# A change to a kernel

A Trainium2 kernel in raw Bass. Each change is traced through the code before it is run; then its result is given, and at the end why.

## The inputs

From the reference program:

~~~python
D_MODEL = 1024
BATCH = 1
SEQ = 256
DEPTH = 1
PLE_DIM = 256
EPS = 1e-6
SSD_HEADS = 16
SSD_HEAD_DIM = 64
SSD_INNER = SSD_HEADS * SSD_HEAD_DIM
SSD_GROUPS = 2
SSD_STATE = 64
SSD_CONV = 4
SSD_CHUNK = 128
SSD_CONV_CH = SSD_INNER + 2 * SSD_GROUPS * SSD_STATE
ATT_HEADS = 16
ATT_HEAD_DIM = 64
ATT_INNER = ATT_HEADS * ATT_HEAD_DIM
MOBA_BLOCK = 256
MOBA_TOPK = 3
MOBA_QCHUNK = 16
ROPE_THETA = 10000.0
IN_SPLITS = (SSD_INNER, SSD_CONV_CH, SSD_HEADS, ATT_INNER, ATT_INNER, ATT_INNER, D_MODEL, D_MODEL)
IN_WIDTH = 7440
N_GROUPS = 4
EXPERTS_PER_GROUP = 8
TOPK_IN_GROUP = 2
D_EXPERT = 256
CHUNK = 64
HEAD_SIZE = 64
D_RWKV = D_MODEL
N_RWKV_HEADS = D_RWKV // HEAD_SIZE
D_CONV = D_MODEL
CONV_WIDTH = 31
D_DECAY_LORA = 64
D_AAA_LORA = 64
D_GATE_LORA = 128
D_FF = 4 * D_MODEL
N_BRANCHES = 2
RMS_EPS = 1e-6
LN_EPS = 1e-5
GN_EPS = 64e-5
DECAY_OFFSET = 0.5
COL_RKV = 3 * D_RWKV
COL_GLU = 2 * D_CONV
COL_GATE = N_BRANCHES * D_MODEL
_drawn_inputs = setup_inputs
def setup_inputs(seed=0):
    out = dict(first_inputs(seed))
    for name, value in second_inputs(seed + 1).items():
        if name != "x":
            out[name + "_2"] = value
    return out
def setup_inputs(seed=0):
    import zlib
    import numpy as np
    out = dict(_drawn_inputs(seed))
    spreads = {}
    factors = {'b_router_group': 8.0,
     'b_router_expert': 3.037,
     'ple_norm_w': 5.988,
     'b_gate_2': 3.402,
     'aaa_a0_2': 4.016,
     'k_k_2': 47.617,
     'k_a_2': 3.591,
     'ln_x_g_2': 4.08,
     'ln_x_b_2': 8.0,
     'conv_b_2': 4.31,
     'conv_ln_g_2': 3.192,
     'conv_ln_b_2': 8.0,
     'norm_ff_g_2': 3.181}
    for name, (base, spread) in spreads.items():
        noise = np.random.default_rng([zlib.crc32(name.encode()), seed]).standard_normal(out[name].shape)
        drawn = base * np.exp(spread * noise) if base else spread * noise
        out[name] = __import__('jax').numpy.asarray(drawn.astype(out[name].dtype))
    for name, factor in factors.items():
        out[name] = (out[name] * factor).astype(out[name].dtype)
    return out
~~~

## The kernel

This version passes the check below. Parts that the changes do not touch are left out, as marked.

~~~python
import math
from contextlib import ExitStack
import numpy as np
import concourse.bass as bass
from concourse import mybir
F32 = mybir.dt.float32
F32R = mybir.dt.float32r
I32 = mybir.dt.int32
ALU = mybir.AluOpType
ACT = mybir.ActivationFunctionType
AX = mybir.AxisListType
ds = bass.ds
P = 128
SEQ = 256
NT = SEQ // P
D = 1024
KC = D // P
EPS = 1e-6
IN_W = 7440
IN_TW = 496
IN_T = IN_W // IN_TW
IN2_W = 7168
TW = 512
QF = 2 * TW
RING = 4
MOE_RING = 12
PROJ_RING = 6
C_Z, C_XBC, C_DT, C_Q, C_K, C_V, C_GS, C_GA = 0, 1024, 2304, 2320, 3344, 4368, 5392, 6416
NH, DH = 16, 64
# ... lines 30 to 32 left out
Q_IN = 0
# ... lines 34 to 36 left out
Q_MOE = Q_OUT + 8
N_EXP = 32
DE = 256
Q_PLE = Q_MOE + 6 * N_EXP
# ... lines 41 to 48 left out
CONST = {}
def constants():
    i = np.arange(P)
    parts = []
    def put(name, a):
        at = sum(x.shape[1] for x in parts)
        CONST[name] = (at, at + a.shape[1])
        parts.append(np.ascontiguousarray(a, dtype=np.float32))
# ... lines 57 to 79 left out
    return np.concatenate(parts, axis=1)
constants()
N_CONST = max(b for _, b in CONST.values())
class Order:
    def __init__(self, eng, sem):
        self.eng, self.sem, self.base, self.n = eng, sem, 0, 0
    def mark(self, ins):
        ins.then_inc(self.sem, 1)
        self.n += 1
    def settle(self):
        self.eng.wait_ge(self.sem, self.base + self.n)
    def step(self, ins):
        self.mark(ins)
        self.settle()
    def body(self, start, i, per):
        self.base, self.n = start + i * per, 0
    def after(self, start, times, per):
        assert self.n == per, (self.n, per)
        self.base, self.n = start + times * per, 0
    def count(self):
        return self.base + self.n
class Again:
    def __init__(self, sem, before):
        self.sem, self.before = sem, before
    def at(self, n):
        return self.sem, self.before + n
# ... lines 106 to 118 left out
    LOW_DONE.append(sum(split_by_vector(m) == split_by_vector(_n) for m in range(_n + 1)))
def at_turn(counts, n, i, per):
    if not per:
# ... lines 122 to 129 stand in the diff
        def sb(name, shape, dt=F32):
            return ctx.enter_context(nc.sbuf_tensor(name, shape, dt))
        def sem(name):
# ... lines 133 to 136 left out
        const = sb("const", [P, N_CONST])
        cols = sb("cols", [P, len(NORMS), KC])
        mul = sb("mul", [P, 3, KC])
        xres = sb("xres", [P, NT, D])
        t0h = sb("t0h", [P, KC, SEQ], F32R)
# ... lines 142 to 149 stand in the diff
        def con(name):
            a, b = CONST[name]
            return const[:, a:b]
        ident = con("ident")
        def carve(at, *shape):
            n = int(np.prod(shape))
            assert at + n <= WORK, (at, n)
            v = work[:, at:at + n]
            if len(shape) == 1:
# ... lines 159 to 164 stand in the diff
            if len(shape) == 1:
                return v
            names = "abcd"[:len(shape)]
            return v.rearrange(f"p ({' '.join(names)}) -> p {' '.join(names)}", **dict(zip(names, shape)))
# ... lines 169 to 173 left out
        consts_loaded = sem("consts_loaded")
        x_loaded, early_ready = sem("x_loaded"), sem("early_ready")
        vec_loaded = sem("vec_loaded")
        dve_order = sem("dve_order")
        pool_order = sem("pool_order")
        more_raw = proj[:, :, :].rearrange("p t n -> p (t n)")[:, 12232:12232 + (PROJ_RING - RING) * QF]
# ... lines 180 to 183 left out
                return work_raw[:, (s - PROJ_RING) * QF:(s - PROJ_RING + 1) * QF]
            return raw[:, s, :] if s < RING else more_raw[:, (s - RING) * QF:(s - RING + 1) * QF]
        def raw_event(n):
# ... lines 187 to 193 stand in the diff
                eng.wait_ge(lo_by_dve, LOW_DONE[n] + per * i)
            else:
                eng.wait_ge(lo_by_dve if split_by_vector(n) else lo_by_pool, at_turn(LOW_DONE, n, i, per))
        def load(sp, n, pairs, i=0, per=0):
            before = n - (MOE_RING if Q_MOE + RING <= n < Q_PLE else RING)
            if before >= 0:
                wait_low(sp, before, i, per)
            for dst, src in pairs:
                sp.dma_start(dst, src).then_inc(raw_event(n)[0], 16)
        def split_high(act, n, i=0, per=0, width=QF):
            s = n % RING
            full, loaded = raw_event(n)
            act.wait_ge(full, at_turn(RAW_DONE, n, i, per) + loaded)
            wait_from(act, quarter_done, n - RING + 1 + per * i)
            nc.scalar.activation(whi[:, s, 0:width], raw_of(n)[:, 0:width], ACT.Copy).then_inc(hi_ready, 1)
        def split_low(eng, n, i=0, per=0, width=QF):
            s = n % RING
            eng.wait_ge(hi_ready, n + 1 + per * i)
            ins = (nc.vector if split_by_vector(n) else nc.gpsimd).tensor_tensor(
                wlo[:, s, 0:width], raw_of(n)[:, 0:width], whi[:, s, 0:width].bitcast(F32), ALU.subtract)
            ins.then_inc(lo_by_dve if split_by_vector(n) else lo_by_pool, 1)
# ... lines 215 to 218 left out
        def pair_view(buf, n, width):
            return buf[:, n % RING, 0:2 * width].rearrange("p (k n) -> p k n", k=2)
        def wide_quarter(pe, n, q, dst, hi, lo, width=TW, i=0, per=0, begun=False):
            wait_low(pe, n, i, per)
            wh, wl = pair_view(whi, n, width), pair_view(wlo, n, width)
# ... lines 224 to 238 left out
        def load_square(sp, n, w, quarters=range(8), order="(k p) n -> p k n"):
# ... lines 240 to 243 left out
        def square_product(pe, n, hi, lo, waits, turn=None):
            for s, v in waits:
                pe.wait_ge(s, v)
            for c in range(2):
                for q in range(4):
                    if turn is not None and c == 0:
                        pe.wait_ge(*turn.done(2 * q + 2))
                    wide_quarter(pe, n + 4 * c + q, q, bank[2 * c:2 * c + 2], hi, lo)
        class Turn:
            turned = sem("turned")
            high = sem("turned_high")
            low = sem("turned_low")
            index = splits = 0
            def __init__(self, src, gain, hi, lo):
                self.src = src
                self.gain, self.hi, self.lo = gain, hi, lo
                self.banks, self.chunks = Turn.index * (KC // 2), Turn.splits * KC
                Turn.index += 1
                Turn.splits += hi is not None
            def written(self, banks=KC // 2):
                return self.turned, self.banks + banks
            def done(self, chunks=KC):
                return self.low, self.chunks + chunks
            def part(self, k):
                return bank[4 + k // 2][:, (k % 2) * SEQ:(k % 2) * SEQ + SEQ]
            def pe(self, pe, waits, banks=range(KC // 2)):
                for s, v in waits:
                    pe.wait_ge(s, v)
                for b in banks:
                    for kk in range(2):
                        for t in range(NT):
                            at = kk * SEQ + t * P
                            tr = nc.tensor.transpose(bank[4 + b][:, at:at + P], self.src[:, t, (2 * b + kk) * P:(2 * b + kk + 1) * P],
                                                     ident)
                    tr.then_inc(self.turned, 1)
            def act(self, act, used, chunks=range(KC)):
                wait_from(act, quarter_done, used)
                for k in chunks:
                    if k % 2 == 0:
                        act.wait_ge(*self.written(k // 2 + 1))
                    scale = 1.0 if self.gain is None else self.gain[:, k:k + 1]
                    nc.scalar.activation(self.hi[:, k, :], self.part(k), ACT.Copy if self.gain is None else ACT.Identity,
                                         scale=scale).then_inc(self.high, 1)
            def dve(self, dve, chunks=range(KC)):
                for k in chunks:
                    dve.wait_ge(self.high, self.chunks + 2 * (k // 2) + 2)
                    hi = self.hi[:, k, :].bitcast(F32)
                    if self.gain is None:
                        ins = nc.vector.tensor_tensor(self.lo[:, k, :], self.part(k), hi, ALU.subtract)
                    else:
                        ins = nc.vector.scalar_tensor_tensor(out=self.lo[:, k, :], in0=self.part(k),
                                                             scalar=self.gain[:, k:k + 1], in1=hi,
                                                             op0=ALU.mult, op1=ALU.subtract)
                    ins.then_inc(self.low, 1)
        def in_rows(v):
            return v.rearrange("p (f k) -> p f k", k=KC)
        def by_chunk(v):
            return v.rearrange("p (k f) -> p f k", k=KC)
        class RmsNorm:
            squared, mean, root, normed = sem("rms_squared"), sem("rms_mean"), sem("rms_root"), sem("rms_normed")
            index = squares = 0
            def __init__(self, src, xn, stat, parts=1):
                self.src, self.xn, self.stat, self.parts = src, xn, stat, parts
                self.before = RmsNorm.index
                RmsNorm.index += 1
                RmsNorm.squares += NT * parts
                self.all_squared = RmsNorm.squares
            def ready(self, tiles=NT):
                return self.normed, NT * self.before + tiles
            def act_table(self, act):
                nc.scalar.activation(early[:, self.before:self.before + 1],
                                     ident[:, 0:1] if self.before else early[:, 0:1], ACT.Sqrt)
            def act_squares(self, act, part, ready):
                f = slice(part * D // self.parts, (part + 1) * D // self.parts)
                for t in range(NT):
                    act.wait_ge(*ready(t))
                    at = NT * part + t
                    nc.scalar.activation(self.xn[:, t, f], self.src[:, t, f], ACT.Square,
                                         accum_out=self.stat[:, at:at + 1]).then_inc(self.squared, 1)
            def act_root(self, act):
                act.wait_ge(self.mean, self.before + 1)
                nc.scalar.activation(self.stat[:, 0:NT], self.stat[:, 0:NT], ACT.Sqrt).then_inc(self.root, 1)
            def act(self, act, ready):
                self.act_table(act)
                for part in range(self.parts):
# ... lines 329 to 334 stand in the diff
                                                       ALU.add))
                nc.vector.tensor_scalar(self.stat[:, 0:NT], self.stat[:, 0:NT], 1.0 / D, EPS,
# ... lines 337 to 358 stand in the diff
        convT = carve(2048 + 2590, XCH, SEQ)
        xdt = carve(7198, NT, D)
        xdtd = carve(9246, D)
# ... lines 362 to 366 left out
        xs = proj[:, :, C_XBC:C_XBC + D]
        cwT = tiny(8, 50)
        dtb, alog, dsk = tiny(58, 16), tiny(74, 16), tiny(90, 16)
        s_raw, s_neg, s_exp, s_u = (tiny(106 + 32 * j, NT, 16) for j in range(4))
        dt, dA = tiny(234, NT, 16), tiny(266, NT, 16)
        ecum = tiny(298, NT, 16)
        edec = tiny(330, 16)
        acum = dif[:, 0, 0, 0:64].rearrange("p (t a h) -> p t a h", t=NT, a=2)
        rows = carve(13470, P)
        cum = carve(13598, NT, 2, 16)
        xbc_turned, xbc_copied = sem("xbc_turned"), sem("xbc_copied")
        taps_turned, taps_ready = sem("taps_turned"), sem("taps_ready")
        conv_done, conv_active = sem("conv_done"), sem("conv_active")
        x_back, x_split, cb_done = sem("x_back"), sem("x_split"), sem("cb_done")
# ... lines 381 to 390 left out
        turn_y = Turn(y, gain("ssd_norm_w"), t0h, t0l)
# ... lines 392 to 399 left out
        posf = tiny(0, NT)
        amax, asum = tiny(2, 4, 2), tiny(10, 2, 2, 2)
        posi = sb("posi", [P, NT], I32)
        pos_loaded = sem("pos_loaded")
        sin_arg, sin_done = sem("sin_arg"), sem("sin_done")
# ... lines 405 to 407 left out
        turn_att = Turn(yatt, None, t0h, t0l)
        merged = proj[:, :, C_GS:C_GS + D]
        att_merged = sem("att_merged")
        turn_m = Turn(merged, None, t0h, t0l)
        mixed = sem("mixed")
        PAIRS = NH // 2
# ... lines 414 to 442 stand in the diff
                act.dma_start(dst, row(A[name][0], NH)).then_inc(vec_loaded, 16)
# ... lines 444 to 450 stand in the diff
                    split_low(pool, q, j, 4, 2 * IN_TW)
            with pool.Fori(0, (Q_ATT + 4 - Q_SSD) // 4) as j:
                for q in range(4):
# ... lines 454 to 465 left out
            pool.wait_ge(*heads_gated.at(5))
            with pool.Fori(0, (Q_END - ahead) // 4) as j:
                for q in range(4):
# ... lines 469 to 479 stand in the diff
                tile(p)
                for part in between.get(p, ()):
                    part(pe)
                if 9 <= p < 13:
                    pe_sums(pe, p - 9)
                if 10 <= p < 14:
                    pe_diagonal(pe, p - 10)
# ... lines 487 to 500 stand in the diff
                    split_high(act, Q_IN + 4 * p + q, width=2 * IN_TW)
                evac(p - 1)
                for part in between.get(p - 1, ()):
                    part(act)
# ... lines 505 to 510 left out
        def pe_xbc(pe):
            pe.wait_ge(evac_in, NT * XBC_TILES)
            pe.wait_ge(vec_loaded, N_VEC)
            pe.wait_ge(*turn_a.done())
            for b in range(XCH // 2):
                if b == 4:
                    pe.wait_ge(xbc_copied, 1)
                for kk in range(2):
                    for t in range(NT):
                        c = C_XBC + (2 * b + kk) * P
                        tr = nc.tensor.transpose(bank[4 + b % 4][:, kk * SEQ + t * P:kk * SEQ + (t + 1) * P],
# ... lines 522 to 530 stand in the diff
                mm = nc.tensor.matmul(bank[6][:, 32 * t + 16:32 * t + 32], con("ones"), dA[:, t, :],
                                      start=True, stop=True)
# ... lines 533 to 539 stand in the diff
                    for c in range(4):
                        tr = nc.tensor.transpose(bank[4 + 2 * t + h][:, c * P:(c + 1) * P],
                                                 convT[:, 4 * h + c, t * P:(t + 1) * P], ident)
                    tr.then_inc(x_back, 1)
        def pe_cb(pe):
            pe.wait_ge(x_split, 2 * NT)
            nc.tensor.transpose(bank[4][:, 0:P], convT[:, 8, 0:P], ident)
# ... lines 547 to 551 left out
            mm.then_inc(cb_done, 1)
# ... lines 553 to 582 left out
        def dve_ssd(dve, order):
            dve.wait_ge(vec_loaded, N_VEC)
            dve.wait_ge(evac_in, NT * XBC_TILES)
            order.mark(nc.vector.memset(xbcT[:, :, 0:PAD], 0.0))
            order.step(nc.vector.tensor_tensor(s_raw, proj[:, :, C_DT:C_DT + NH],
                                               dtb.unsqueeze(1).to_broadcast([P, NT, NH]), ALU.add))
            nc.vector.scalar_tensor_tensor(out=s_neg, in0=s_raw, scalar=-1.0, in1=s_raw, op0=ALU.mult,
                                           op1=ALU.min).then_inc(dt_arg, 1)
            for b in range(XCH // 2):
# ... lines 592 to 601 stand in the diff
                    if w == 0:
                        order.mark(nc.vector.tensor_scalar(convT[:, c, :], xbcT[:, c, 0:SEQ], tap, None, ALU.mult))
                    else:
                        ins = nc.vector.scalar_tensor_tensor(out=convT[:, c, :], in0=xbcT[:, c, w:w + SEQ], scalar=tap,
                                                             in1=convT[:, c, :], op0=ALU.mult, op1=ALU.add)
                        if w < 3:
                            order.mark(ins)
                        else:
                            ins.then_inc(conv_done, 1)
# ... lines 611 to 629 left out
            for t in range(NT):
                for h in range(2):
                    dve.wait_ge(x_back, 2 * t + h + 1)
                    src = bank[4 + 2 * t + h]
# ... lines 634 to 638 left out
            dve.wait_ge(cb_done, 1)
# ... lines 640 to 663 left out
            def differences(q):
                for t in range(NT):
                    dve.wait_ge(abc_done, 2 * q + t + 1)
                    wait_from(dve, mt_ready, 2 * (q - 1) + t + 1)
                    for h in range(4):
                        e = 4 * q + h
                        ins = nc.vector.tensor_scalar(dif[:, t, h, :], bank[6 + t][:, h * P:(h + 1) * P],
# ... lines 671 to 673 left out
                    ins.then_inc(dif_ready, 1)
# ... lines 675 to 691 left out
            for t in range(NT):
                nc.vector.tensor_tensor(y[:, t, :], y[:, t, :], proj[:, t, C_Z:C_Z + D], ALU.mult).then_inc(y_gated, 1)
            dve.wait_ge(y_squared, 4)
            nc.vector.tensor_scalar(stat[:, 0:4], stat[:, 0:4], 1.0 / 512, EPS, ALU.mult, ALU.add).then_inc(y_mean, 1)
            dve.wait_ge(y_root, 1)
            order.step(nc.vector.reciprocal(stat[:, 0:4], stat[:, 0:4]))
            for t in range(NT):
                for g in range(2):
                    o = y[:, t, 512 * g:512 * g + 512]
                    nc.vector.tensor_scalar(o, o, stat[:, 2 * t + g:2 * t + g + 1], None, ALU.mult).then_inc(y_normed, 1)
# ... lines 702 to 709 left out
        def act_dt_exp(act):
            act.wait_ge(vec_loaded, N_VEC)
# ... lines 712 to 722 left out
        def act_z(act):
            act.wait_ge(evac_in, NT * Z_TILES)
            for t in range(NT):
                z = proj[:, t, C_Z:C_Z + D]
# ... lines 727 to 736 left out
        def act_squares(act):
            act.wait_ge(y_gated, NT)
            act.wait_ge(diag_done, 8)
            for t in range(NT):
                for g in range(2):
                    nc.scalar.activation(xdt[:, t, 512 * g:512 * g + 512], y[:, t, 512 * g:512 * g + 512], ACT.Square,
                                         accum_out=stat[:, 2 * t + g:2 * t + g + 1]).then_inc(y_squared, 1)
            act.wait_ge(y_mean, 1)
            nc.scalar.activation(stat[:, 0:4], stat[:, 0:4], ACT.Sqrt).then_inc(y_root, 1)
        def act_after_in(act):
            turn_y.act(act, Q_SSD)
            act.wait_ge(evac_in, NT * IN_T)
            for c in (C_GS, C_GA):
                for t in range(NT):
                    g = proj[:, t, c:c + D]
                    nc.scalar.activation(g, g, ACT.Sigmoid).then_inc(gate_active, 1)
            for q in range(4, 8):
                split_high(act, Q_SSD + q)
            for q in range(4):
# ... lines 756 to 761 stand in the diff
            order.settle()
            order.step(nc.vector.tensor_scalar(tr1, ang, 1.0 / TWO_PI, None, ALU.mult))
            order.step(nc.vector.tensor_scalar(tr1, tr1, 12582912.0, None, ALU.add))
# ... lines 765 to 776 left out
        def act_angles(act):
            act.wait_ge(sin_arg, 1)
            nc.scalar.activation(sinb, sinb, ACT.Sin).then_inc(sin_done, 1)
            nc.scalar.activation(cosb, cosb, ACT.Sin).then_inc(sin_done, 1)
        ATT_DVE, ATT_POOL = 14, 22
        def rotate(eng, ops, order, i):
            if isinstance(i, int) and i == 0:
                eng.wait_ge(sin_done, 2)
                eng.wait_ge(evac_in, NT * IN_T)
# ... lines 786 to 789 left out
            for x in range(2):
                for a, c in ((0, C_Q), (1, C_K)):
                    src = proj[:, :, ds(c + P * (2 * i + x), P)].rearrange("p t (h a d) -> p t h a d", h=2, a=2)
                    x1, x2 = src[:, :, :, 0, :], src[:, :, :, 1, :]
# ... lines 794 to 849 left out
        def act_attention(act):
            def copy_qk(i):
                for x in range(2):
                    act.wait_ge(qk_turned, 2 * i + x + 1)
                    nc.scalar.copy(qkT[x].rearrange("p a s -> p (a s)"), bank[6 + x][:, :]).then_inc(qk_copied, 1)
            def step(i, more=True):
                for z in range(4):
# ... lines 857 to 861 left out
                    nc.scalar.activation(sc[z][:, P:384], sc[z][:, P:384], ACT.Exp, bias=amax[:, z, 1:2],
                                         scale=DH ** -0.5, accum_out=asum[:, x, 1, h:h + 1]).then_inc(exped, 1)
                for z in range(4):
                    act.wait_ge(p_turned, 4 * i + z + 1)
                    nc.scalar.copy(pT[z], bank[2 + z][:, 0:384]).then_inc(p_copied, 1)
# ... lines 867 to 987 left out
        def gu_loads(sp, n, e, q, u=0, per=0):
# ... lines 989 to 994 left out
        def down_load(sp, n, e, c, u=0, per=0):
# ... lines 996 to 1020 left out
        def router_loads(act):
# ... lines 1022 to 1030 left out
            act.dma_start(fnw, row(A["final_norm_w"], D)).then_inc(emb_loaded.sem, 16)
        def act_router(act):
            act.wait_ge(router_loaded, 64)
            nc.scalar.activation(rwh[:, :, :], rw, ACT.Copy).then_inc(rw_high, 1)
# ... lines 1035 to 1039 left out
            nc.scalar.copy(logit_t, bank[2][0:36, 0:SEQ]).then_inc(logits_copied, 1)
# ... lines 1041 to 1043 left out
            nc.scalar.copy(emb_t.rearrange("p k s -> p (k s)"), bank[4][:, :]).then_inc(emb_copied, 1)
            def copy_ple(h):
                for t in range(NT):
                    act.wait_ge(*ple_done.at(2 * (1 - h) + t + 1))
                    nc.scalar.copy(ple[:, t, 512 * h:512 * h + 512], bank[4 + 2 * h + t][:, :]).then_inc(ple_copied, 1)
# ... lines 1049 to 1054 left out
        def pe_router(pe):
# ... lines 1056 to 1064 left out
            for k in range(KC):
                pe.wait_ge(*turn_e.done(k + 1))
# ... lines 1067 to 1102 left out
        def dve_router(dve, order):
# ... lines 1104 to 1143 left out
            for j in range(JOBS):
                for t in range(NT):
                    ins = nc.vector.tensor_scalar(pick[:, j, t, :], con("slot"), key[:, t, j:j + 1], None, ALU.is_equal)
                    if (j, t) != (JOBS - 1, NT - 1):
                        order.mark(ins)
            ins.then_inc(picked, 1)
# ... lines 1150 to 1191 left out
        def act_gather(act, J, par):
            act.wait_ge(xg_raw, 2 * J + 2)
            nc.scalar.activation(t0h[:, :, par * P:(par + 1) * P], xgf, ACT.Copy).then_inc(xg_high, 1)
        def dve_gather_low(dve, J, par):
            dve.wait_ge(xg_high, J + 1)
            s = slice(par * P, (par + 1) * P)
            nc.vector.tensor_tensor(t0l[:, :, s], xgf, t0h[:, :, s].bitcast(F32), ALU.subtract).then_inc(xg_low, 1)
# ... lines 1199 to 1279 left out
        def act_experts(act):
# ... lines 1281 to 1283 left out
            def high(E, e_par):
                act.wait_ge(hid_turned, E + 1)
                nc.scalar.activation(t1h[:, 2 * e_par:2 * e_par + 2, 0:P],
                                     bank[2][:, 0:2 * P].rearrange("p (c s) -> p c s", c=2),
                                     ACT.Copy).then_inc(hid_high, 1)
# ... lines 1289 to 1466 left out
        def dve_ple(dve, order):
            norm_p.dve(dve, order)
            turn_p.dve(dve)
            for h in range(2):
                for t in range(NT):
# ... lines 1472 to 1474 left out
                    nc.vector.tensor_tensor(xres[:, t, f], xres[:, t, f], sgate[:, t, f], ALU.add).then_inc(gate_used, 1)
# ... lines 1476 to 1487 left out
        shifted = [carve(1024 * b, NT, TW) for b in range(2)]
# ... lines 1489 to 1496 left out
        rowbuf = [carve(11248 + 512 * b, TW) for b in range(2)]
        gT, g2 = lay(14592, SEQ), carve(12272, D)
        st2 = tiny(0, 16)
        norm_g = RmsNorm(xres, xn, stat)
        turn_g = Turn(xn, gain("norm_mix_g_2"), t0h, t0l)
        row_loaded, shift_loaded = ([sem(f"{n}{b}") for b in range(2)] for n in ("row_loaded", "shift_loaded"))
        row_used = sem("row_used")
        evac2 = Again(evac_in, NT * IN_T)
        lora_loaded = Again(router_loaded, 64)
# ... lines 1506 to 1513 stand in the diff
        c_copied = Again(ple_copied, 4)
        c_mean = Again(y_mean, 1)
        c_squared = Again(y_squared, 2 * NT)
# ... lines 1517 to 1535 left out
        def sp_in2(sp):
            v = A["w_in_2"][0].rearrange("(p k) n -> p k n", k=KC)
            for p, c in enumerate(TILES2):
                for q in range(4):
                    n = Q_IN2 + 4 * p + q
                    load(sp, n, [(pair_view(raw, n, TW), v[:, 2 * q:2 * q + 2, c * TW:(c + 1) * TW])])
# ... lines 1542 to 1559 left out
        def lora_loads(act):
            act.wait_ge(*norm_f.ready())
            def ld(dst, src):
                act.dma_start(dst, src).then_inc(lora_loaded.sem, 16)
# ... lines 1564 to 1581 left out
        def pe_in2(pe):
            turn_g.pe(pe, [norm_g.ready(), (gate_used, 4)])
            pe.wait_ge(*turn_g.done())
# ... lines 1585 to 1605 left out
            def first_chunks():
# ... lines 1607 to 1609 left out
                tr.then_inc(taps2_turned.sem, 1)
# ... lines 1611 to 1657 left out
        def act_in2(act):
# ... lines 1659 to 1667 left out
            def evac(p):
# ... lines 1669 to 1679 left out
                else:
                    f = slice((p - RKV2) * TW, (p - RKV2 + 1) * TW)
                    for t in range(NT):
                        nc.scalar.copy(rkv[:, t, f], bank[b + t][:, :]).then_inc(evac2.sem, 1)
# ... lines 1684 to 1689 left out
            for p in range(1, 13):
# ... lines 1691 to 1706 left out
                if 8 <= p < 12:
                    for w in range(8 * (p - 8), min(8 * (p - 7), W2)):
                        nc.scalar.activation(tap_diag[:, w, :], ident, ACT.Copy,
                                             scale=taps2[:, w * K2 + K2 - 1:w * K2 + K2]).then_inc(diag_made, 1)
                if p == 9:
                    act.wait_ge(*state_decay_done.at(1))
                    nc.scalar.activation(sdec, bank[4][:, 0:KC], ACT.Exp, scale=-S_DECAY).then_inc(state_decay_ready.sem, 1)
                if p == 12:
# ... lines 1715 to 1717 left out
                    nc.scalar.activation(FIRST[0], cs, ACT.Exp, scale=-S_DECAY).then_inc(pexp.sem, 1)
                    nc.scalar.activation(FIRST[2], cs, ACT.Exp, scale=S_DECAY).then_inc(pexp.sem, 1)
# ... lines 1720 to 1723 left out
                    nc.scalar.activation(FIRST[1], FIRST[1], ACT.Exp, scale=-S_DECAY).then_inc(pexp.sem, 1)
# ... lines 1725 to 1749 left out
        def dve_in2(dve, order):
            norm_g.dve(dve, order)
            turn_g.dve(dve)
            dve.wait_ge(*norm_g.ready())
# ... lines 1754 to 1757 left out
            dve.wait_ge(*turn_g.done())
            nc.vector.tensor_tensor(hT, t0h[:, :, :].bitcast(F32), t0l[:, :, :].bitcast(F32), ALU.add).then_inc(xw_ready, 1)
# ... lines 1760 to 1779 left out
            dve.wait_ge(*taps2_turned.at(1))
            nc.vector.tensor_copy(taps2, bank[6][:, 0:2 * P]).then_inc(taps2_ready.sem, 1)
            copy_u(0)
            dve.wait_ge(*taps2_ready.at(1))
            def convolve(at, steps):
                for z in range(at, min(at + steps, W2 * len(CONV_SETS))):
# ... lines 1786 to 1788 left out
                    for c in CONV_SETS[z // W2]:
# ... lines 1790 to 1793 left out
                        else:
                            ins = nc.vector.scalar_tensor_tensor(out=cvT[:, c, :] if w == W2 - 1 else partial(c),
# ... lines 1796 to 1799 left out
                            else:
                                ins.then_inc(conv2_done.sem, 1)
# ... lines 1802 to 1819 left out
        def pe_conv_back(pe):
# ... lines 1821 to 1823 left out
            pe.wait_ge(*taps2_ready.at(1))
# ... lines 1825 to 1851 left out
        def act_conv(act):
            def high(b):
                act.wait_ge(*c_active.at(2 * b + 2))
                r = slice(2 * b, 2 * b + 2)
                nc.scalar.activation(conv_parts(b)[0][:, r, :], cvT[:, r, :], ACT.Copy).then_inc(c_high.sem, 1)
            for b in range(KC // 2):
                act.wait_ge(*turn_c.written(b + 1))
                for k in (2 * b, 2 * b + 1):
                    nc.scalar.activation(cvT[:, k, :], turn_c.part(k), ACT.Silu, scale=gain("conv_ln_g_2")[:, k:k + 1],
                                         bias=gain("conv_ln_b_2")[:, k:k + 1]).then_inc(c_active.sem, 1)
# ... lines 1862 to 1916 left out
        HALF = [slice(64 * a, 64 * a + 64) for a in range(2)]
# ... lines 1918 to 1959 left out
        def pe_heads(pe):
# ... lines 1961 to 2164 left out
            def output_gate(h):
                if h:
                    pe.wait_ge(*turn_h.done(4))
# ... lines 2168 to 2172 left out
            def last():
# ... lines 2174 to 2184 left out
                pe.wait_ge(*turn_h.done(2))
# ... lines 2186 to 2196 left out
                pe.wait_ge(*turn_h.done(4))
# ... lines 2198 to 2203 left out
                for j in range(4, 8):
                    if j % 2 == 0:
                        pe.wait_ge(*turn_h.done(j + 2))
# ... lines 2207 to 2212 left out
        def act_heads(act):
            def decays(p):
                act.wait_ge(cs_done, p + 1)
                cs = bank[4][:, 0:2 * P].rearrange("p (t s) -> p t s", t=NT)
                nc.scalar.activation(Rt, cs, ACT.Exp, scale=-S_DECAY).then_inc(pexp.sem, 1)
                nc.scalar.activation(Pi, cs, ACT.Exp, scale=S_DECAY).then_inc(pexp.sem, 1)
            def decays_before(p):
                act.wait_ge(pdiff, p + 1)
                nc.scalar.activation(At, At, ACT.Exp, scale=-S_DECAY).then_inc(pexp.sem, 1)
            def copy_ar(p, c):
                act.wait_ge(*hturned.at(2 * p + 1))
                nc.scalar.copy(AR[c].rearrange("p t a s -> p (t a s)"), bank[5][:, :]).then_inc(ft_copied.sem, 1)
            def copy_bk(p):
                act.wait_ge(*hturned.at(2 * p + 2))
                nc.scalar.copy(BK.rearrange("p a t s -> p (a t s)"), bank[4][:, :]).then_inc(ft_copied.sem, 1)
            def grown(p, b, lev):
                for g in range(2):
                    r = slice(2 * g, 2 * g + 2)
                    act.wait_ge(x_made, 2 * (LEV - 1) * p + 2 * lev + g - 1)
                    if lev < LEV - 1:
                        new = bank[2 + g][:, 0:2 * P].rearrange("p (a u s) -> p a u s", a=2, u=2)
                        nc.scalar.copy(halves(Xm[:, r, :], lev)[0], halves(new[:, 0], lev)[0]).then_inc(xm_copied.sem, 1)
                        nc.scalar.copy(halves(XD[b][:, r, :], lev)[1], halves(new[:, 1], lev)[1]).then_inc(xt_copied, 1)
# ... lines 2236 to 2238 left out
            def diagonal(p, b):
                act.wait_ge(xt_copied, XT_COPIES * p + 2 * (LEV - 2))
                for r in HALF:
                    nc.scalar.copy(XT[b][r, :, r], XD[b][r, :, :]).then_inc(xt_copied, 1)
# ... lines 2243 to 2245 left out
            def copy_u(p, t):
                act.wait_ge(*u_made.at(2 * p + t + 1))
                nc.scalar.copy(Uo[:, t, :], bank[6][:, P:2 * P]).then_inc(uo_copied, 1)
# ... lines 2249 to 2283 left out
            def first():
# ... lines 2285 to 2288 left out
                for t in range(NT):
                    nc.scalar.activation(gates[:, t, 3 * TW:4 * TW], bank[2 + t][:, :], ACT.Sigmoid).then_inc(evac2.sem, 1)
# ... lines 2291 to 2327 left out
        def dve_heads(dve, order):
# ... lines 2329 to 2384 left out
            def mask(p, lev):
                for g in range(2):
                    dve.wait_ge(y_made, 2 * LEV * p + 2 * lev + g + 1)
                    y = bank[g][:, 0:P].rearrange("p (u s) -> p u s", u=2)
                    if lev == LEV - 1:
                        ins = nc.vector.tensor_copy(Ym[HALF[1], 2 * g:2 * g + 2, :], y[HALF[1]])
                    else:
                        ins = nc.vector.tensor_tensor((Xm if lev == 0 else Ym)[:, 2 * g:2 * g + 2, :], y,
                                                      con(f"level{lev}").unsqueeze(1).to_broadcast([P, 2, 64]), ALU.mult)
                    ins.then_inc(y_masked.sem, 1)
# ... lines 2395 to 2546 left out
        def pe_out2(pe):
# ... lines 2548 to 2550 left out
            pe.wait_ge(*turn_f.done())
# ... lines 2552 to 2611 left out
        def act_out2(act):
# ... lines 2613 to 2635 left out
            def high(j):
                for b in range(2):
                    act.wait_ge(*ff_turned.at(2 * j + b + 1))
                    nc.scalar.activation(t1h[:, 2 * b:2 * b + 2, :], bank[2 + b][:, :].rearrange("p (c s) -> p c s", c=2),
                                         ACT.Copy).then_inc(ff_high.sem, 1)
# ... lines 2641 to 2657 left out
        def dve_out2(dve, order):
            for c in range(2):
                dve.wait_ge(quarter_done, Q_RWKV + c + 7)
                for t in range(NT):
                    o = merged2[:, t, c * TW:(c + 1) * TW]
                    order.step(nc.vector.tensor_tensor(o, o, bank[2 * c + t][:, :], ALU.mult))
                    nc.vector.tensor_tensor(o, o, gates[:, t, D + c * TW:D + (c + 1) * TW], ALU.add).then_inc(merged2_ready.sem, 1)
# ... lines 2665 to 2683 left out
            for h in range(2):
                for t in range(NT):
                    o = xres[:, t, 512 * h:512 * h + 512]
# ... lines 2687 to 2692 left out
        def _(sp):
# ... lines 2694 to 2699 left out
            for t in range(NT):
                sp.wait_ge(*norm_l.ready(t + 1))
                sp.dma_start(out[t * P:(t + 1) * P, :], xres[:, t, :]).then_inc(out_done, 16)
            sp.wait_ge(out_done, 16 * NT)
        @block.gpsimd
        def _(pool):
            pool_stream(pool)
# ... lines 2707 to 2718 stand in the diff
            act_router(act)
            act_experts(act)
            act_overflow(act)
# ... lines 2722 to 2724 left out
            act_heads(act)
            act_out2(act)
        @block.vector
# ... lines 2728 to 2736 stand in the diff
            dve_experts(dve)
            dve_overflow(dve)
            dve_ple(dve, order)
# ... lines 2740 to 2754 left out
def kernel(**inputs):
# ... lines 2756 to 2760 left out
    given["const"] = constants()
    for name, a in given.items():
        arrays["in_" + name] = a
        views[name] = nc.dram_tensor("in_" + name, a.shape, mybir.dt.from_np(a.dtype), kind="ExternalInput").ap()
# ... lines 2765 to 2768 left out
~~~

## The check

Each version is built for the chip and then run in the instruction-level simulator with its race detector on. The run must end, and the outputs must be finite and agree with the reference within bounds. A version can fail by a data race, a semaphore race, a deadlock, NaN or inf, wrong values, a read of memory that it has not written, or a refusal by the build. The simulator fills memory that was never written with NaN and refuses most reads of bytes that still belong to an earlier tile.

## Change 1, to the kernel above

~~~diff
--- before.py
+++ after.py
@@ -122,8 +122,10 @@
         return counts[n]
     span = JOB if per < JOB and JOB % per == 0 and n + JOB < Q_PLE and n >= Q_MOE - PROJ_RING else per
     return counts[n] + (counts[n + span] - counts[n]) * per // span * i
-NORMS = ["attn_norm_w", "moe_norm_w", "ple_norm_w", "ssd_norm_w", "norm_mix_g_2", "norm_ff_g_2",
-         "conv_ln_g_2", "conv_ln_b_2"]
+BY_ROW = ["attn_norm_w", "moe_norm_w", "ple_norm_w", "norm_mix_g_2", "norm_ff_g_2", "conv_ln_g_2", "conv_ln_b_2"]
+BY_CHUNK = ["ssd_norm_w"]
+NORMS = BY_ROW + BY_CHUNK
+TURNED = 50 + KC * len(BY_CHUNK)
 def build(nc, A, out):
     ctx = ExitStack()
     with ctx:
@@ -142,8 +144,10 @@
         t0l = sb("t0l", [P, KC, SEQ], F32R)
         t1h = sb("t1h", [P, 4, SEQ], F32R)
         t1l = sb("t1l", [P, 4, SEQ], F32R)
+        proj_at = nc.sbuf_base
         proj = sb("proj", [P, NT, IN_W])
         WORK = 14320
+        work_at = nc.sbuf_base
         work = sb("work", [P, WORK])
         small = sb("small", [P, 360])
         bank = [ctx.enter_context(nc.psum_tensor(f"bank{b}", [P, 512], F32)) for b in range(8)]
@@ -159,6 +163,8 @@
                 return v
             names = "abcd"[:len(shape)]
             return v.rearrange(f"p ({' '.join(names)}) -> p {' '.join(names)}", **dict(zip(names, shape)))
+        def rounded_over(base, name, at, *shape):
+            return nc.alloc_sbuf_tensor_at(name, [P, *shape], F32R, offset=base + 4 * at)
         def tiny(at, *shape):
             n = int(np.prod(shape))
             v = small[:, at:at + n]
@@ -187,7 +193,7 @@
             s = slot(n)
             if s < PROJ_RING:
                 return raw_full[s], 0
-            return ((x_loaded, 16), (consts_loaded, 32), (vec_loaded, N_VEC), (sin_done, 2), (cb_done, 1),
+            return ((x_loaded, 16), (consts_loaded, 48), (vec_loaded, N_VEC), (sin_done, 2), (cb_done, 1),
                     (x_split, 2 * NT))[s - PROJ_RING]
         def wait_low(eng, n, i=0, per=0):
             if Q_MOE - 2 <= n < Q_PLE:
@@ -329,6 +335,17 @@
                     self.act_squares(act, part, lambda t: ready(part, t))
                 self.act_root(act)
             def dve(self, dve, order, gain=None):
+                self.dve_factor(dve, order)
+                for t in range(NT):
+                    if gain is None:
+                        ins = nc.vector.tensor_scalar(by_chunk(self.xn[:, t, :]), in_rows(self.src[:, t, :]),
+                                                      self.stat[:, t:t + 1], None, ALU.mult)
+                    else:
+                        ins = nc.vector.scalar_tensor_tensor(out=self.src[:, t, :], in0=self.src[:, t, :],
+                                                             scalar=self.stat[:, t:t + 1], in1=gain, op0=ALU.mult,
+                                                             op1=ALU.mult)
+                    ins.then_inc(self.normed, 1)
+            def dve_factor(self, dve, order):
                 dve.wait_ge(self.squared, self.all_squared)
                 if self.parts == 2:
                     order.step(nc.vector.tensor_tensor(self.stat[:, 0:NT], self.stat[:, 0:NT], self.stat[:, NT:2 * NT],
@@ -337,22 +354,14 @@
                                         ALU.mult, ALU.add).then_inc(self.mean, 1)
                 dve.wait_ge(self.root, self.before + 1)
                 order.step(nc.vector.reciprocal(self.stat[:, 0:NT], self.stat[:, 0:NT]))
-                for t in range(NT):
-                    if gain is None:
-                        ins = nc.vector.tensor_scalar(by_chunk(self.xn[:, t, :]), in_rows(self.src[:, t, :]),
-                                                      self.stat[:, t:t + 1], None, ALU.mult)
-                    else:
-                        ins = nc.vector.scalar_tensor_tensor(out=self.src[:, t, :], in0=self.src[:, t, :],
-                                                             scalar=self.stat[:, t:t + 1], in1=gain, op0=ALU.mult,
-                                                             op1=ALU.mult)
-                    ins.then_inc(self.normed, 1)
         def gain(name):
             return cols[:, NORMS.index(name), :]
         xn = carve(0, NT, D)
         stat = tiny(0, 8)
         early = tiny(346, 10)
         norm_a = RmsNorm(xres, xn, stat)
-        turn_a = Turn(xn, gain("attn_norm_w"), t0h, t0l)
+        turn_a = Turn(xres, gain("attn_norm_w"), t0h, t0l)
+        xfactor = tiny(356, NT)
         evac_in = sem("evac_in")
         y = carve(0, NT, D)
         xbcT = carve(2048, XCH, PAD + SEQ)
@@ -414,29 +423,31 @@
         TILES1 = [2, 3, 4, 0, 1] + list(range(5, IN_T))
         XBC_TILES, Z_TILES = 3, 5
         def in_views(q, j):
-            v = A["w_in"][0].rearrange("(p k) n -> p k n", k=KC)
+            v = A["w_in"][0].rearrange("(k p) n -> p k n", k=KC)
             return v[:, 2 * q:2 * q + 2, IN_TW * j:IN_TW * (j + 1)]
         def sp_block1(sp):
-            sp.dma_start(xres[:, :, :], A["x"][0].rearrange("(t p) n -> p t n", p=P)).then_inc(x_loaded, 16)
+            v = A["x"][0].rearrange("(t p) n -> p t n", p=P)
+            sp.dma_start(xres[:, :, 0:TW], v[:, :, 0:TW]).then_inc(x_loaded, 16)
             for p, j in enumerate(TILES1):
                 for q in range(4):
                     n = Q_IN + 4 * p + q
                     load(sp, n, [(pair_view(raw, n, IN_TW), in_views(q, j))])
+                    if n == Q_IN:
+                        sp.dma_start(xres[:, :, TW:D], v[:, :, TW:D]).then_inc(vec_loaded, 16)
             load_square(sp, Q_SSD, A["w_ssd_out"][0])
             load_square(sp, Q_ATT, A["w_attn_out"][0])
             load_square(sp, Q_OUT, A["w_out"][0])
         def row(ap, n):
             return ap.rearrange("(a n) -> a n", a=1).to_broadcast([P, n])
         def act_loads(act):
-            act.dma_start(const[:, :], A["const"]).then_inc(consts_loaded, 16)
-            act.dma_start(cols[:, 0, :], A[NORMS[0]][0].rearrange("(p k) -> p k", k=KC)).then_inc(consts_loaded, 16)
+            act.dma_start(const[:, 0:P], A["const"][:, 0:P]).then_inc(consts_loaded, 16)
+            act.dma_start(rows[96:96 + KC, :], A[NORMS[0]][0].rearrange("(k p) -> k p", k=KC)).then_inc(consts_loaded, 16)
         def act_vectors(act):
-            for j, name in enumerate(NORMS[1:]):
-                if name == "ssd_norm_w":
-                    with nc.allow_non_contiguous_dma(reason="one gain per partition and chunk"):
-                        act.dma_start(cols[:, 1 + j, :], A[name][0].rearrange("(k p) -> p k", k=KC)).then_inc(vec_loaded, 16)
-                else:
-                    act.dma_start(cols[:, 1 + j, :], A[name][0].rearrange("(p k) -> p k", k=KC)).then_inc(vec_loaded, 16)
+            for j, name in enumerate(BY_ROW[1:]):
+                act.dma_start(cols[:, 1 + j, :], A[name][0].rearrange("(p k) -> p k", k=KC)).then_inc(vec_loaded, 16)
+            for j, name in enumerate(BY_CHUNK):
+                v = A[name] if name == "final_norm_w" else A[name][0]
+                act.dma_start(rows[50 + KC * j:50 + KC * (j + 1), :], v.rearrange("(k p) -> k p", k=KC)).then_inc(vec_loaded, 16)
             act.dma_start(rows[0:40, :], A["conv_w"][0].rearrange("w (k p) -> (w k) p", p=P)).then_inc(vec_loaded, 16)
             act.dma_start(rows[40:50, :], A["conv_b"][0].rearrange("(k p) -> k p", p=P)).then_inc(vec_loaded, 16)
             for dst, name in ((dtb, "dt_bias"), (alog, "a_log"), (dsk, "d_skip")):
@@ -444,7 +455,7 @@
             act.dma_start(mul[:, :, :], A["mu_lora_2"][0].rearrange("a (p k) -> p a k", k=KC)).then_inc(vec_loaded, 16)
             with nc.allow_non_contiguous_dma(reason="256 positions, one per partition"):
                 act.dma_start(posi[:, :], A["positions"][0].rearrange("(t p) -> p t", p=P)).then_inc(pos_loaded, 16)
-        N_VEC = 16 * (len(NORMS) + 5)
+        N_VEC = 16 * (len(NORMS) + 6)
         def pool_stream(pool):
             with pool.Fori(0, IN_T) as j:
                 for q in range(4):
@@ -469,11 +480,14 @@
                     split_low(pool, ahead + q, j, 4)
         def pe_in(pe):
             pe.wait_ge(consts_loaded, 32)
-            turn_a.pe(pe, [norm_a.ready()])
-            pe.wait_ge(*turn_a.done())
+            nc.tensor.transpose(bank[0][:, 0:KC], rows[96:96 + KC, :], ident[96:96 + KC, 96:96 + KC]).then_inc(taps_turned, 1)
+            turn_a.pe(pe, [(x_loaded, 16)], (0, 1))
+            turn_a.pe(pe, [(vec_loaded, 16)], (2, 3))
             def tile(p):
                 wait_from(pe, evac_in, NT * (p - 1))
                 for q in range(4):
+                    if p == 0:
+                        pe.wait_ge(*turn_a.done(2 * q + 2))
                     wide_quarter(pe, Q_IN + 4 * p + q, q, bank[2 * (p % 2):2 * (p % 2) + 2], t0h, t0l, IN_TW)
             between = {3: [pe_xbc], 6: [pe_sums_of_decay, pe_x_back], 7: [pe_cb], 8: [pe_state], 9: [pe_off]}
             for p in range(IN_T):
@@ -487,14 +501,26 @@
             turn_y.pe(pe, [(y_normed, 4)])
             square_product(pe, Q_SSD, t0h, t0l, [(evac_in, NT * IN_T)], turn_y)
         def act_in(act):
+            split_high(act, Q_IN, width=2 * IN_TW)
+            act.wait_ge(taps_ready, 1)
+            turn_a.act(act, 0, range(4))
+            split_high(act, Q_IN + 1, width=2 * IN_TW)
+            turn_a.act(act, 0, range(4, KC))
             for q in range(2, 4):
                 split_high(act, Q_IN + q, width=2 * IN_TW)
+            act.wait_ge(consts_loaded, 32)
+            act.dma_start(const[:, P:N_CONST], A["const"][:, P:N_CONST]).then_inc(consts_loaded, 16)
             act_vectors(act)
+            act.wait_ge(early_ready, 1)
+            norm_a.act(act, lambda part, t: (x_loaded, 16))
             def evac(p):
                 act.wait_ge(quarter_done, Q_IN + 4 * p + 4)
+                if p == 0:
+                    act.wait_ge(early_ready, 2)
                 c = IN_TW * TILES1[p]
                 for t in range(NT):
-                    nc.scalar.copy(proj[:, t, c:c + IN_TW], bank[2 * (p % 2) + t][:, 0:IN_TW]).then_inc(evac_in, 1)
+                    nc.scalar.activation(proj[:, t, c:c + IN_TW], bank[2 * (p % 2) + t][:, 0:IN_TW], ACT.Copy,
+                                         scale=xfactor[:, t:t + 1]).then_inc(evac_in, 1)
             between = {3: [act_dt_exp], 5: [act_dt_ln, act_conv_silu], 6: [act_z], 7: [act_decays], 8: [act_angles], 13: [act_squares]}
             for p in range(1, IN_T):
                 for q in range(4):
@@ -522,9 +548,10 @@
                                                  proj[:, t, c:c + P], ident)
                 tr.then_inc(xbc_turned, 1)
             pe.wait_ge(xbc_copied, 2)
-            nc.tensor.transpose(bank[5][:, 0:50], rows[0:50, :], ident[0:50, 0:50]).then_inc(taps_turned, 1)
+            nc.tensor.transpose(bank[5][:, 0:TURNED], rows[0:TURNED, :], ident[0:TURNED, 0:TURNED]).then_inc(taps_turned, 1)
         def pe_sums_of_decay(pe):
             pe.wait_ge(dA_ready, 1)
+            pe.wait_ge(consts_loaded, 48)
             pe.wait_ge(xbc_copied, XCH // 2)
             for t in range(NT):
                 nc.tensor.matmul(bank[6][:, 32 * t:32 * t + 16], con("tri"), dA[:, t, :], start=True, stop=True)
@@ -533,7 +560,7 @@
             mm.then_inc(cum_done, 1)
         def pe_x_back(pe):
             pe.wait_ge(conv_active, XCH)
-            pe.wait_ge(taps_ready, 1)
+            pe.wait_ge(taps_ready, 2)
             pe.wait_ge(cum_ready, 1)
             for t in range(NT):
                 for h in range(2):
@@ -592,10 +619,12 @@
                 dve.wait_ge(xbc_turned, b + 1)
                 src = bank[4 + b % 4][:, :].rearrange("p (k s) -> p k s", k=2)
                 nc.vector.tensor_copy(xbcT[:, 2 * b:2 * b + 2, PAD:PAD + SEQ], src).then_inc(xbc_copied, 1)
-            dve.wait_ge(taps_turned, 1)
+            dve.wait_ge(taps_turned, 2)
+            order.mark(nc.vector.tensor_copy(cols[:, len(BY_ROW):len(NORMS), :].rearrange("p a k -> p (a k)"),
+                                             bank[5][:, 50:TURNED]))
             nc.vector.tensor_copy(cwT, bank[5][:, 0:50]).then_inc(taps_ready, 1)
             dve.wait_ge(xbc_copied, XCH // 2)
-            dve.wait_ge(taps_ready, 1)
+            dve.wait_ge(taps_ready, 2)
             for w in range(4):
                 for c in range(XCH):
                     tap = cwT[:, w * XCH + c:w * XCH + c + 1]
@@ -756,6 +785,7 @@
                 split_high(act, Q_ATT + q)
         def dve_angles(dve, order):
             dve.wait_ge(pos_loaded, 16)
+            dve.wait_ge(consts_loaded, 48)
             order.step(nc.vector.tensor_copy(posf, posi[:, :]))
             for t in range(NT):
                 order.mark(nc.vector.tensor_scalar(ang[:, t, :], con("freq"), posf[:, t:t + 1], None, ALU.mult))
@@ -1506,8 +1536,8 @@
         glu_ready = Again(y_gated, NT)
         u_turned = Again(xbc_turned, XCH // 2)
         u_copied = Again(xbc_copied, XCH // 2)
-        taps2_turned = Again(taps_turned, 1)
-        taps2_ready = Again(taps_ready, 1)
+        taps2_turned = Again(taps_turned, 2)
+        taps2_ready = Again(taps_ready, 2)
         conv2_done = Again(conv_done, XCH)
         c_var = sem("c_var")
         c_back = Again(x_back, 2 * NT)
@@ -2707,12 +2737,6 @@
         @block.scalar
         def _(act):
             act_loads(act)
-            act.wait_ge(early_ready, 1)
-            norm_a.act(act, lambda part, t: (x_loaded, 16))
-            for q in range(2):
-                split_high(act, Q_IN + q, width=2 * IN_TW)
-            act.wait_ge(consts_loaded, 32)
-            turn_a.act(act, 0)
             act_in(act)
             act_attention(act)
             router_loads(act)
@@ -2728,9 +2752,12 @@
         def _(dve):
             order = Order(dve, dve_order)
             nc.vector.memset(early, 1.0).then_inc(early_ready, 1)
-            norm_a.dve(dve, order)
-            dve.wait_ge(consts_loaded, 32)
+            dve.wait_ge(taps_turned, 1)
+            nc.vector.tensor_copy(cols[:, 0, :], bank[0][:, 0:KC]).then_inc(taps_ready, 1)
+            dve.wait_ge(taps_ready, 1)
             turn_a.dve(dve)
+            norm_a.dve_factor(dve, order)
+            nc.vector.tensor_copy(xfactor, stat[:, 0:NT]).then_inc(early_ready, 1)
             dve_ssd(dve, order)
             dve_attention(dve, order)
             dve_router(dve, order)
~~~

### Trace

1. Hunks in order.
- `NORMS` is split into `BY_ROW` (7) and `BY_CHUNK` (1), and `TURNED` = 58.
- `proj_at`, `work_at` and `rounded_over` are added; no printed line uses them.
- `raw_event` takes consts_loaded 48.
- `RmsNorm.dve` is split: `dve_factor` is the first part, while the loop that increments `normed` stays in `dve`.
- `turn_a` reads `xres`; `xfactor` is `tiny(356, NT)`.
- `w_in` is viewed as "(k p)"; x comes in two halves, the second on `vec_loaded`.
- Constants come in two parts; the gains `attn_norm_w` and `ssd_norm_w` go through `rows[96:104]` and `rows[50:58]`.
- `N_VEC` = 16 * (8 + 6).
- `pe_in` transposes the gain into bank 0 and turns x in two parts.
- `act_in` takes over splitting, turning, the norm and a scaled evacuation.
- The taps transpose widens to 58; taps counts move to 2, and waits for 48 are added.
- The scalar block loses its prologue; the vector block calls `dve_factor` and copies `xfactor`.

2. `vec_loaded` count. The x half is 1 DMA, `BY_ROW[1:]` 6, `BY_CHUNK` 1, conv_w and conv_b 2, the three head vectors 3, and mul 1. That is 14, and `N_VEC` is 16 * 14 = 224. The counts agree.

3. Can the PE's wait for `(vec_loaded, 16)` be met by a gain DMA in place of the x half? `act_vectors` is issued after `turn_a.act(act, 0, range(4, KC))`. Its chunk 6 waits for `written(4)`, so turned = 4. The PE gives that only after `vec_loaded` 16, so no other `vec_loaded` DMA is in flight at that point. The same chain puts `norm_a.act` behind the second half, although its own wait names only `x_loaded`. Closed by `self.written(k // 2 + 1)`.

4. `consts_loaded`. Two DMAs give 32. ScalarE waits for 32 before it issues the third, which gives 48. The PE's wait for 32 therefore means the identity part and `rows[96:104]`. The identity must sit in columns 0:128 of `const`; the `put` calls are left out, so this cannot be checked.

5. Gain transpose. Input `rows[96:104, :]` is [8,128], the identity slice is [8,8], and both start at partition 96, a legal row start in the Trainium skill's TensorE page. The output is [128,8] in bank 0. DVE copies it after taps_turned 1 and waits on its own taps_ready 1. Tile 0 first writes bank 0 after `turn_a.done(2)`. DVE can increment `low` only after the copy has completed, so the bank is free of overlap.

6. Layout and values. Chunk k of `xres` is columns 128k to 128k+127. `w_in` under "(k p)" pairs the same features, and `cols[:, 0, k]` holds the gain at 128k+p. Banks 0 and 1 of the turn read columns 0:512, the first x DMA; banks 2 and 3 read the second. The row factor moves behind the product: `evac` scales by `xfactor`, and a per-token factor commutes with the matmul. All `proj` tiles go through `evac`.

7. Does tile 0 deadlock? ScalarE splits quarter 0, waits for taps_ready 1, copies chunks 0 to 3, splits quarter 1, copies chunks 4 to 7, splits quarters 2 and 3, and then does the squares. DVE runs `turn_a.dve` first and then waits for `squared` = 2. ScalarE reaches the squares without waiting for an evacuation. `mean` 1 and `root` 1 follow, then early_ready 2. `evac(0)` then has quarter_done 4 and early_ready 2. No cycle here.

8. `xfactor` occupies 356 to 357 of `small`, after `early` at 346 to 355 and below 360. DVE's `order.step` on the reciprocal precedes the copy. In `rows`, partitions 0 to 57 are written later than 96 to 103 and are disjoint from them. `pe_xbc` waits for `N_VEC` before reading `rows[0:58]`. `cols` from bank 5 columns 50:58 is marked on the order semaphore before the taps. The `taps2` counts start from 2, matching two transposes and two copies.

9. `normed`. Before the change, `norm_a.dve` ran `ins.then_inc(self.normed, 1)` for t = 0 and 1, leaving 2. Now the vector block calls only `norm_a.dve_factor(dve, order)`, which increments `mean` and waits for `root`. The following copy increments `early_ready`. Is the missing 2 made up elsewhere? `ready` still reads `return self.normed, NT * self.before + tiles`. `before` comes from `RmsNorm.index`, which norm_a still advances to 1. The diff touches neither line and adds no increment of `normed`.

10. Later norms by hand. The second RmsNorm constructed has before = 1, and its `ready()` is normed >= 4. Its `dve` raises `normed` from 0 to 2. The last in a chain of m norms waits in `sp` for `norm_l.ready(t + 1)`. With norm_l constructed last, that is 2(m-1)+1 and 2(m-1)+2, against a total of 2(m-1) increments. The final output wait for t = 0 is one short and for t = 1 two short.

11. Could a later norm on DVE supply the count in time? The turn after a norm is `Turn.pe` with `norm.ready()`, as `norm_g` shows in `pe_in2`. Meanwhile DVE, after `norm.dve`, runs the turn's `dve`, as in `dve_ple` (`norm_p.dve` then `turn_p.dve`). That waits on `high`, which needs `turned` from the waiting PE. DVE therefore cannot reach the next norm. ScalarE waits on `turned` as well. The router's own setup lines are left out, but `pe_router` waits on `turn_e.done`, and the shown pattern in `dve_in2` and `pe_in2` has the same closure.

12. Weighing. The reordered first tile, the shared `vec_loaded` and the bank 0 reuse all close on printed waits. The identity's column place stays unseen and has no evidence against it. The count on `normed` is short by 2 on every schedule, so the forecast is that the PE stops at the first later norm's ready wait and the run never ends.

Verdict before the run: it deadlocks (chance of passing: 4 in 100).

### Result

The version deadlocked.

~~~text
DeadlockException: Deadlock detected!
simulate(): machine quiescent with 26 timeline(s) still parked — deadlock:
  core 0 I-1365: parked on SemWait { wait: SyncWait { sync_type: semaphore, id: 106, ant_name: Some("hi_ready"), wait_mode: sem_ge_reg, wait_value: None, wait_reg: Some("Pool_tmp_1362") }, receive_overhead_ns: 35 }
  core 0 I-2013: parked on SemWait { wait: SyncWait { sync_type: semaphore, id: 116, ant_name: Some("turned"), wait_mode: sem_ge_imm, wait_value: Some(17), wait_reg: None }, receive_overhead_ns: 8 }
  core 0 I-256: parked on SemWait { wait: SyncWait { sync_type: semaphore, id: 108, ant_name: Some("lo_by_dve"), wait_mode: sem_ge_imm, wait_value: Some(5), wait_reg: None }, receive_overhead_ns: 0 }
[cut]
~~~

## Trying a fix

Step 9 found this fault: `normed` stays 2 short. The parked `turned` >= 17 is one past the 16 of `turn_a`, `turn_y`, `turn_att` and `turn_m`, so likely the next turn, held by step 10's wait. Two increments on the `xfactor` copies restore every count; the message is cut.

~~~diff
--- before.py
+++ after.py
@@ -517,5 +517,5 @@
                 act.wait_ge(quarter_done, Q_IN + 4 * p + 4)
                 if p == 0:
-                    act.wait_ge(early_ready, 2)
+                    act.wait_ge(*norm_a.ready())
                 c = IN_TW * TILES1[p]
                 for t in range(NT):
@@ -2758,5 +2758,6 @@
             turn_a.dve(dve)
             norm_a.dve_factor(dve, order)
-            nc.vector.tensor_copy(xfactor, stat[:, 0:NT]).then_inc(early_ready, 1)
+            for t in range(NT):
+                nc.vector.tensor_copy(xfactor[:, t:t + 1], stat[:, t:t + 1]).then_inc(norm_a.normed, 1)
             dve_ssd(dve, order)
             dve_attention(dve, order)
~~~

The two column copies raise `normed` to 2 after the settled reciprocal, and `evac(0)` waits for exactly that before reading `xfactor`. Later `ready()` counts, left-out ones included, keep their old base, and `early_ready` ends at 1 as before. No space is added. The run stopped before most later blocks, so a wrong count or a race there could still have been hidden, though the printed taps counts agree. Chance of passing: 84 in 100.

The patched version passed the check.

The pass confirms that the two missing increments were the fault and that no later wait was short. It does not show that the patched version runs on a chip, where it was not tried. The patch cures the fault: `norm_a` again supplies what `NT * self.before + tiles` counts, and `evac(0)` waits for the copies themselves. It gives up only the single copy of `xfactor`, now two. The base in `ready` could be mended instead.

## Why change 1 failed

The rule comes from the code: a wait for more than the total of a semaphore's increments never ends. Before the change each norm ran the loop that holds `ins.then_inc(self.normed, 1)`, so the number of norms constructed was a true measure of the increments. A chip would likely hang too (not run): the Trainium skill's page on debugging hangs names unsatisfiable semaphore waits as a cause.

The trace in hindsight. The forecast was right. Steps 9 and 10 decided it and hold. Step 11 rests partly on left-out router lines, inferred from `pe_in2` and `dve_in2`; the run is in line with that inference. Step 10's remark on `norm_l` assumes that it is constructed last, which is not printed. Step 4's doubt about the identity's columns is settled, and step 6's layout reasoning is borne out, by the patched version, which keeps both and passes.

To carry over. When one instance of a class with shared semaphores stops performing its increments, recompute the base that later instances derive from the instance count, separately for each semaphore that the class shares, or supply the increments from the code that replaces it.
